# A change to a kernel

A Trainium2 kernel in Tile for eight cores. Each change is traced through the code before it is run; then its result is given, and at the end why.

## The reference

~~~python
import jax, jax.numpy as jnp
from jax import lax
import numpy as np
D_MODEL = 1024
BATCH = 1
SEQ = 1024
DEPTH = 1
CHUNK = 64
N_HEADS_SB = 8
HEAD_DIM_SB = 64
D_SB = N_HEADS_SB * HEAD_DIM_SB
N_GROUPS_SGU = 8
GROUP_DIM_SGU = 64
D_SGU = N_GROUPS_SGU * GROUP_DIM_SGU
SGU_CHUNK = 128
Q_BLOCK = 128
EPS = 1e-6
IN_WIDTHS = (D_SB, D_SB, D_SB, D_SB, D_SGU, D_SGU, D_SGU, D_MODEL, D_MODEL)
D_IN = 4 * D_SB + 3 * D_SGU + 2 * D_MODEL
kernel_name = 'stickbreak_sgu_gated_hybrid'
def rmsnorm(x, g):
    xf = x.astype(jnp.float32)
    y = xf * lax.rsqrt(jnp.mean(xf * xf, axis=-1, keepdims=True) + EPS)
    return (y * g.astype(jnp.float32)).astype(x.dtype)
def split_points():
    pts, acc = [], 0
    for w in IN_WIDTHS[:-1]:
        acc += w
        pts.append(acc)
    return pts
def stick_breaking_attention(q, k, v):
    b, s, h, dh = q.shape
    scale = dh ** -0.5
    qf = q.astype(jnp.float32).transpose(0, 2, 1, 3) * scale
    kf = k.astype(jnp.float32).transpose(0, 2, 1, 3)
    vf = v.astype(jnp.float32).transpose(0, 2, 1, 3)
    outs = []
    for start in range(0, s, Q_BLOCK):
        end = start + Q_BLOCK
        qb = qf[:, :, start:end]
        kb = kf[:, :, :end]
        vb = vf[:, :, :end]
        z = jnp.einsum('bhqd,bhkd->bhqk', qb, kb)
        t_idx = start + jnp.arange(Q_BLOCK)[:, None]
        s_idx = jnp.arange(end)[None, :]
        before = s_idx < t_idx
        log_keep = jnp.where(before, jax.nn.log_sigmoid(-z), 0.0)
        log_stick = lax.cumsum(log_keep, axis=3, reverse=True) - log_keep
        log_w = jax.nn.log_sigmoid(z) + log_stick
        w = jnp.where(before, jnp.exp(log_w), 0.0)
        outs.append(jnp.einsum('bhqk,bhkd->bhqd', w, vb))
    o = jnp.concatenate(outs, axis=2)
    return o.transpose(0, 2, 1, 3).astype(q.dtype)
def spatial_gating(u, v, ln_g, ln_b, w_s, b_s):
    b, s, g, c = v.shape
    vf = v.astype(jnp.float32)
    mu = jnp.mean(vf, axis=-1, keepdims=True)
    var = jnp.mean(jnp.square(vf - mu), axis=-1, keepdims=True)
    vn = (vf - mu) * lax.rsqrt(var + EPS) * ln_g.astype(jnp.float32) + ln_b.astype(jnp.float32)
    vn = vn.reshape(b, s // SGU_CHUNK, SGU_CHUNK, g, c)
    pos = jnp.arange(SGU_CHUNK)
    mask = (pos[None, :] // CHUNK) <= (pos[:, None] // CHUNK)
    w = jnp.where(mask[None], w_s.astype(jnp.float32), 0.0)
    mixed = jnp.einsum('gts,bnsgc->bntgc', w, vn) + b_s.astype(jnp.float32).T[None, None, :, :, None]
    return u * mixed.reshape(b, s, g, c).astype(u.dtype)
def setup_float32(seed: int = 0) -> dict:
    key = jax.random.key(0)
    ks = jax.random.split(key, 13)
    f32 = jnp.float32
    x = jax.random.normal(ks[0], (BATCH, SEQ, D_MODEL), f32)
    norm_g = 1.0 + 0.1 * jax.random.normal(ks[1], (DEPTH, D_MODEL), f32)
    w_in = jax.random.normal(ks[2], (DEPTH, D_MODEL, D_IN), f32) * D_MODEL ** -0.5
    sgu_ln_g = 1.0 + 0.1 * jax.random.normal(ks[3], (DEPTH, N_GROUPS_SGU, GROUP_DIM_SGU), f32)
    sgu_ln_b = 0.1 * jax.random.normal(ks[4], (DEPTH, N_GROUPS_SGU, GROUP_DIM_SGU), f32)
    w_spatial = jax.random.normal(ks[5], (DEPTH, N_GROUPS_SGU, SGU_CHUNK, SGU_CHUNK), f32) * SGU_CHUNK ** -0.5
    b_spatial = 1.0 + 0.1 * jax.random.normal(ks[6], (DEPTH, N_GROUPS_SGU, SGU_CHUNK), f32)
    w_up_a = jax.random.normal(ks[7], (DEPTH, D_SB, D_MODEL), f32) * D_SB ** -0.5
    w_up_b = jax.random.normal(ks[8], (DEPTH, D_SGU, D_MODEL), f32) * D_SGU ** -0.5
    w_out = jax.random.normal(ks[9], (DEPTH, D_MODEL, D_MODEL), f32) * D_MODEL ** -0.5
    final_norm_g = 1.0 + 0.1 * jax.random.normal(ks[10], (D_MODEL,), f32)
    return {'x': x, 'norm_g': norm_g, 'w_in': w_in, 'sgu_ln_g': sgu_ln_g, 'sgu_ln_b': sgu_ln_b,
            'w_spatial': w_spatial, 'b_spatial': b_spatial, 'w_up_a': w_up_a, 'w_up_b': w_up_b,
            'w_out': w_out, 'final_norm_g': final_norm_g}
def reference_float32(x, norm_g, w_in, sgu_ln_g, sgu_ln_b, w_spatial, b_spatial, w_up_a, w_up_b, w_out, final_norm_g):
    b, s, _ = x.shape
    pts = split_points()
    for l in range(DEPTH):
        h = rmsnorm(x, norm_g[l])
        proj = jnp.einsum('bsd,de->bse', h, w_in[l])
        q, k, v, z_a, u_b, v_b, z_b, g_a, g_b = jnp.split(proj, pts, axis=-1)
        y_a = stick_breaking_attention(
            q.reshape(b, s, N_HEADS_SB, HEAD_DIM_SB),
            k.reshape(b, s, N_HEADS_SB, HEAD_DIM_SB),
            v.reshape(b, s, N_HEADS_SB, HEAD_DIM_SB)).reshape(b, s, D_SB) * jax.nn.silu(z_a)
        y_b = spatial_gating(
            jax.nn.gelu(u_b).reshape(b, s, N_GROUPS_SGU, GROUP_DIM_SGU),
            jax.nn.gelu(v_b).reshape(b, s, N_GROUPS_SGU, GROUP_DIM_SGU),
            sgu_ln_g[l], sgu_ln_b[l], w_spatial[l], b_spatial[l]).reshape(b, s, D_SGU) * jax.nn.silu(z_b)
        p_a = jnp.einsum('bse,ed->bsd', y_a, w_up_a[l])
        p_b = jnp.einsum('bse,ed->bsd', y_b, w_up_b[l])
        merged = jax.nn.sigmoid(g_a) * p_a + jax.nn.sigmoid(g_b) * p_b
        x = x + jnp.einsum('bsd,de->bse', merged, w_out[l])
    return rmsnorm(x, final_norm_g)
_drawn_inputs = setup_float32
def setup_float32(seed=0):
    import zlib
    import numpy as np
    out = dict(_drawn_inputs(seed))
    spreads = {}
    factors = {'sgu_ln_g': 3.47, 'sgu_ln_b': 3.425, 'b_spatial': 2.735}
    for name, (base, spread) in spreads.items():
        noise = np.random.default_rng([zlib.crc32(name.encode()), seed]).standard_normal(out[name].shape)
        drawn = base * np.exp(spread * noise) if base else spread * noise
        out[name] = __import__('jax').numpy.asarray(drawn.astype(out[name].dtype))
    for name, factor in factors.items():
        out[name] = (out[name] * factor).astype(out[name].dtype)
    return out
def setup_inputs():
    return {k: jnp.asarray(v).astype(jnp.bfloat16) for k, v in setup_float32(0).items()}
def reference(**inputs):
    out = reference_float32(**{k: v.astype(jnp.float32) for k, v in inputs.items()})
    return jax.tree.map(lambda v: v.astype(jnp.bfloat16), out)
~~~

## The kernel

This version passes the check below.

~~~python
from contextlib import ExitStack
from concourse import mybir
import concourse.bass as bass
from concourse.libnrt import PhysicalAddress, get_dma_mask_from_physical
from concourse.replica_groups import logical_to_physical_core_id
BF = mybir.dt.bfloat16
F32 = mybir.dt.float32
ACT = mybir.ActivationFunctionType
ALU = mybir.AluOpType
ENG = mybir.EngineType
EPS = 1e-6
def input_shard_spec():
    return {}
def kernel(tc, ins, outs):
    nc = tc.nc
    x, w_in = ins["x"][0], ins["w_in"][0]
    out = outs[0][0]
    mult, add = ALU.mult, ALU.add
    pid = nc.partition_id()
    def after(inst, dep, why):
        tc.add_manual_dep(inst.ins, dep.ins.name, mybir.DependencyInfo(mybir.DependencyClass.Sync, mybir.DependencyReason.DATA), reason=why)
    with (
        tc.sbuf_pool(name="cst", bufs=1) as cst,
        tc.sbuf_pool(name="big", bufs=1) as big,
        tc.sbuf_pool(name="wk", bufs=2) as wk,
        tc.psum_pool(name="psA", bufs=3) as psA,
        ExitStack() as attention_psum,
        ExitStack() as tail_psum,
    ):
        psG = attention_psum.enter_context(tc.psum_pool(name="psG", bufs=1))
        hTo = big.tile([128, 8, 8, 16], BF, name="hTo")
        hT2 = big.tile([128, 2, 8, 512], BF, name="hT")
        hT = [hT2[:, c] for c in range(2)]
        xc_t = big.tile([128, 512], BF, name="xc_t")
        xc_s = big.tile([128, 4], F32, name="xc_s")
        xc_sr = big.tile([128, 8, 4], F32, name="xc_sr")
        yb = big.tile([128, 8, 64], BF, name="yb")
        yb_r = big.tile([128, 8, 64], BF, name="yb_r")
        ya = [big.tile([128, 4, 64], BF, name=f"ya{c}") for c in range(2)]
        ya_p = [big.tile([128, 8, 64], BF, name=f"ya_r{c}") for c in range(2)]
        ya_r = [t[0:64] for t in ya_p]
        fin = [big.tile([128, 256], BF, name=f"fin{i}") for i in range(4)]
        fin_all = hT2[:].rearrange("p c k t -> p (c k t)").rearrange("p (s d) -> p s d", s=8)
        with tc.collective(
            replica_groups=[list(range(8))],
            shared_outs=[hT2[:], xc_sr[:], yb_r[:], ya_r[0], ya_r[1]],
            sems=9,
        ) as cc, tc.manual_schedule(engines={ENG.PE, ENG.Activation, ENG.DVE, ENG.Pool, ENG.SP}):
            xt = big.tile([128, 4, 1024], BF, name="xt")
            xc = big.tile([128, 4, 128], BF, name="xc")
            wqk = big.tile([128, 8, 2, 64], BF, name="wqk")
            wn = big.tile([128, 8, 5, 64], BF, name="wn")
            def load_seg(eng, dst, seg):
                return eng.dma_start(out=dst, in_=w_in[:, bass.ds(pid * 64 + seg * 512, 64)].rearrange("(k p) c -> p k c", p=128))
            ngr = cst.tile([8, 128], BF, name="ngr")
            nc.scalar.dma_start(out=ngr[:], in_=ins["norm_g"][0].rearrange("(k p) -> k p", p=128))
            for b in range(4):
                (nc.scalar if b == 2 else nc.sync).dma_start(out=xt[:, b, :], in_=x[b * 128:(b + 1) * 128, :])
            for k in (0, 4):
                for a in range(2):
                    nc.sync.dma_start(out=wqk[:, k:k + 4, a, :], in_=w_in[k * 128:(k + 4) * 128, bass.ds(pid * 64 + a * 512, 64)].rearrange("(k p) c -> p k c", p=128))
            for s in range(5):
                if s == 0:
                    nc.sync.dma_start(out=xc[:], in_=x[512:1024, bass.ds(pid * 128, 128)].rearrange("(b p) c -> p b c", p=128))
                load_seg(nc.sync, wn[:, :, s, :], s + 2)
            wg = big.tile([128, 8, 2048], BF, name="wg")
            held = []
            wg_src = w_in[:, 3584:5632].rearrange("(k p) c -> p k c", p=128)
            warm = cst.tile([128, 1], F32, name="warm")
            wz = cst.tile([128, 512], BF, name="wz")
            nc.vector.memset(wz[:], 0.0)
            pz = psG.tile([128, 512], F32, name="pz", tag="g1")
            def keep_warm(n):
                for _ in range(n):
                    nc.tensor.matmul(pz[:], wz[:, 0:128], wz[:], start=True, stop=True)
            keep_warm(4)
            ident = cst.tile([128, 128], BF, name="ident")
            nc.gpsimd.memset(ident[:], 1.0)
            nc.gpsimd.affine_select(out=ident[:], in_=ident[:], compare_op=ALU.is_equal, fill=0.0, base=0, pattern=[[-1, 128]], channel_multiplier=1)
            epst = cst.tile([128, 1], F32, name="epst")
            nc.gpsimd.memset(epst[:], EPS)
            phalf = cst.tile([128, 8], F32, name="phalf")
            nc.gpsimd.memset(phalf[:], -0.5)
            m01 = cst.tile([128, 128], BF, name="m01")
            nc.gpsimd.memset(m01[:], 1.0)
            nc.gpsimd.affine_select(out=m01[:], in_=m01[:], compare_op=ALU.is_gt, fill=0.0, base=0, pattern=[[1, 128]], channel_multiplier=-1)
            negtri = cst.tile([128, 128], BF, name="negtri")
            nc.gpsimd.memset(negtri[:], -1.0)
            nc.gpsimd.affine_select(out=negtri[:], in_=negtri[:], compare_op=ALU.is_ge, fill=0.0, base=0, pattern=[[-1, 128]], channel_multiplier=1)
            for t in ya_p:
                nc.gpsimd.memset(t[64:128], 0.0)
            negones = cst.tile([128, 128], BF, name="negones")
            nc.gpsimd.memset(negones[:], -1.0)
            nc.scalar.activation(warm[:], epst[:], ACT.Sqrt)
            gT = cst.tile([128, 8], BF, name="gT")
            pg0 = psA.tile([128, 8], BF, name="pg0", tag="A")
            nc.tensor.transpose(pg0[:], ngr[:], ident[0:8, 0:8])
            nc.vector.tensor_copy(gT[:], pg0[:])
            gX = cst.tile([128, 8, 128], BF, name="gX")
            nc.vector.tensor_copy(gX[:, 0:4, :], gT[:, 0:4].unsqueeze(2).to_broadcast([128, 4, 128]))
            nc.scalar.activation(gX[:, 4:8, :], gT[:, 4:8].unsqueeze(2).to_broadcast([128, 4, 128]), ACT.Copy)
            gO = cst.tile([128, 1], F32, name="gO")
            nc.gpsimd.tensor_copy(gO[:], gT[:, bass.ds(pid, 1)])
            ss = cst.tile([128, 8], F32, name="ss")
            rs = cst.tile([128, 8], F32, name="rs")
            rhi = cst.tile([128, 8], BF, name="rhi")
            rsB = big.tile([128, 1024], F32, name="rsB")
            qT = big.tile([128, 1024], BF, name="qT")
            kT = big.tile([128, 1024], BF, name="kT")
            def square(b, eng):
                junk = wk.tile([128, 1024], BF, name="junk")
                if eng == "act":
                    nc.scalar.activation(junk[:], xt[:, b, :], ACT.Square, accum_out=ss[:, b:b + 1])
                else:
                    nc.vector.scalar_tensor_tensor(junk[:], xt[:, b, :], 1.0, xt[:, b, :], mult, mult, accum_out=ss[:, b:b + 1])
            def x_block(b):
                pt = psA.tile([128, 8, 128], BF, name="pt", tag="A")
                for k in range(8):
                    nc.tensor.transpose(pt[:, k, :], xt[:, b, k * 128:(k + 1) * 128], ident[:])
                nc.vector.tensor_tensor(hT[0][:, :, b * 128:(b + 1) * 128], pt[:], gX[:], mult)
            def row_scale(c):
                b4 = slice(c * 4, c * 4 + 4)
                nc.scalar.activation(rs[:, b4], ss[:, b4], ACT.Sqrt, scale=1.0 / 1024, bias=epst[:])
                nc.vector.reciprocal(rs[:, b4], rs[:, b4])
                nc.vector.tensor_copy(rhi[:, b4], rs[:, b4])
            def row_bcast(c):
                pr = psG.tile([128, 512], F32, name="pr", tag="g2")
                for b in range(4):
                    bb = c * 4 + b
                    nc.tensor.matmul(pr[:, b * 128:(b + 1) * 128], rhi[:, bb:bb + 1].to_broadcast([128, 128]), ident[:], start=True, stop=True)
                return pr
            def qk_mm(c, pq, ks, lo=0, hi=512):
                for k in ks:
                    nc.tensor.matmul(pq[:, lo:hi], wqk[:, k].rearrange("p a c -> p (a c)"), hT[c][:, k, lo:hi], start=(k == 0 and lo == 0), stop=(k == 7), skip_group_check=True)
            def qk_out(c, pq):
                cs = slice(c * 512, (c + 1) * 512)
                nc.vector.scalar_tensor_tensor(qT[0:64, cs], pq[0:64, :], 0.125, rsB[0:64, cs], mult, mult)
                for h in range(2):
                    def odd(t):
                        return t.rearrange("p (n two t) -> p n two t", two=2, t=128)[:, :, h, :]
                    nc.vector.tensor_tensor(odd(kT[h * 64:h * 64 + 64, cs]), odd(pq[64:128, :]), odd(rsB[64:128, cs]), mult)
                nc.vector.tensor_copy(qT[64:128, cs], qT[0:64, cs])
            def own_tile_mm():
                pt = psG.tile([128, 512], BF, name="pt", tag="g1")
                for b in range(4):
                    nc.tensor.transpose(pt[:, b * 128:(b + 1) * 128], xc[:, b, :], ident[:])
                nc.vector.tensor_scalar(xc_t[:], pt[:], gO[:], None, mult)
                cc.remote_dma_broadcast_einops(hT[1], xc_t[:], remote_sem=cc.sems[7], repeat="R p f -> S p R f")
                cc.wait_inc(cc.sems[7], 16, acquire=[hT[1]])
            def own_tile_sums():
                for b in range(4):
                    junk = wk.tile([128, 1024], BF, name="junk")
                    nc.scalar.activation(junk[:, 0:128], xc[:, b, :], ACT.Square, accum_out=xc_s[:, b:b + 1])
                cc.remote_dma_broadcast_einops(xc_sr[:], xc_s[:], remote_sem=cc.sems[8], repeat="R p f -> S p R f")
                cc.wait_inc(cc.sems[8], 16, acquire=[xc_sr[:]])
            lngb = cst.tile([128, 64], BF, name="lngb")
            lnbb = cst.tile([128, 64], BF, name="lnbb")
            wsp = cst.tile([128, 128], BF, name="wsp")
            bsp = cst.tile([128, 1], BF, name="bsp")
            held.append(nc.sync.dma_start(out=wsp[:], in_=ins["w_spatial"][0, bass.ds(pid, 1)].rearrange("o t s -> (o t) s")))
            nc.sync.dma_start(out=lngb[:], in_=ins["sgu_ln_g"][0, bass.ds(pid, 1), :].to_broadcast([128, 64]))
            nc.sync.dma_start(out=lnbb[:], in_=ins["sgu_ln_b"][0, bass.ds(pid, 1), :].to_broadcast([128, 64]))
            nc.sync.dma_start(out=bsp[:], in_=ins["b_spatial"][0, bass.ds(pid, 1)].rearrange("o t -> t o"))
            fg4 = cst.tile([128, 256], BF, name="fg4")
            xo = big.tile([128, 4, 256], BF, name="xo")
            x_own = x.rearrange("(g m p) (h d) -> h m p g d", g=4, m=2, h=4)[:, :, bass.ds(pid * 16, 16)]
            for q in range(4):
                for k in range(0, 8, 4):
                    nc.sync.dma_start(out=wg[:, k:k + 4, q * 512:(q + 1) * 512], in_=wg_src[:, k:k + 4, q * 512:(q + 1) * 512])
                    h, m = q, k // 4
                    if m == 0:
                        nc.sync.dma_start(out=fg4[h * 32:(h + 1) * 32, :], in_=ins["final_norm_g"].rearrange("(h d) -> h d", h=4)[h:h + 1, :].to_broadcast([32, 256]))
                    nc.sync.dma_start(out=xo[h * 32 + m * 16:h * 32 + (m + 1) * 16], in_=x_own[h, m])
            wub = big.tile([128, 4, 1024], BF, name="wub")
            wua = big.tile([128, 4, 1024], BF, name="wua")
            wo = big.tile([128, 8, 1024], BF, name="wo")
            for w, name in ((wub, "w_up_b"), (wua, "w_up_a")):
                for k in (0, 2):
                    nc.sync.dma_start(out=w[:, k:k + 2], in_=ins[name][0].rearrange("(k p) d -> p k d", p=128)[:, k:k + 2])
            wo_src = ins["w_out"][0].rearrange("(k p) d -> p k d", p=128)
            for k in range(2):
                nc.sync.dma_start(out=wo[:, k:k + 1], in_=wo_src[:, k:k + 1])
            tg = big.tile([128, 16, 128], BF, name="tg")
            def gates_mm(q):
                pg = (psG if q == 2 else psA).tile([128, 4, 128], F32, name="pg", tag="g2" if q == 2 else "A")
                for i in range(4):
                    m = q * 4 + i
                    for k in range(8):
                        nc.tensor.matmul(pg[:, i, :], wg[:, k, m * 128:(m + 1) * 128], hTo[:, k].rearrange("p m a -> p (m a)"), start=(k == 0), stop=(k == 7))
                return pg
            raw = big.tile([128, 8, 5, 64], BF, name="raw")
            def nat_mm(b, pn, lo, hi):
                for k in range(8):
                    nc.tensor.matmul(pn[:, lo:hi], hT[b // 4][:, k, b % 4 * 128:(b % 4 + 1) * 128], wn[:, k].rearrange("p a c -> p (a c)")[:, lo:hi], start=(k == 0), stop=(k == 7))
            def nat_out(b, pn):
                nc.vector.tensor_scalar(raw[:, b].rearrange("p a c -> p (a c)"), pn[:], rs[:, b:b + 1], None, mult)
            def nat_block(b):
                pn = (psG if b == 3 else psA).tile([128, 320], F32, name="pn", tag="g0" if b == 3 else "A")
                nat_mm(b, pn, 0, 320)
                nat_out(b, pn)
            groups = [
                [(1, 4, 0), (1, 5, 512), (1, 7, 896)],
                [(0, 0, 0), (0, 1, 512), (0, 3, 896)],
                [(1, 6, 0), (0, 2, 256)],
                [(1, 0, 0), (1, 1, 512)],
                [(1, 2, 0), (1, 3, 512)],
            ]
            gw = [1024, 1024, 512, 1024, 1024]
            gtag = ["g0", "g1", "g2", "g0", "g1"]
            where = {(c, j): (g, off) for g, gr in enumerate(groups) for c, j, off in gr}
            SP = [big.tile([128, gw[g]], BF, name=f"SP{g}") for g in range(5)]
            W = [big.tile([128, gw[g]], BF, name=f"W{g}") for g in range(5)]
            PS = {}
            def tstart(c, j):
                return max(j * 128, c * 512)
            def cols(t, c, j, b0, b1):
                g, off = where[(c, j)]
                o = off - tstart(c, j)
                return t[g][:, o + b0 * 128:o + b1 * 128]
            def phase1(g):
                ps = psG.tile([128, gw[g]], F32, name=f"ps{g}", tag=gtag[g])
                PS[g] = ps
                for c, j, off in groups[g]:
                    t0, t1 = tstart(c, j), (c + 1) * 512
                    half = slice(j % 2 * 64, j % 2 * 64 + 64)
                    nc.tensor.matmul(ps[:, off:off + t1 - t0], kT[half, j * 128:(j + 1) * 128], qT[half, t0:t1], start=(off % 512 == 0), stop=False, skip_group_check=True, tile_position=(j % 2 * 64, 0))
            def softplus(g):
                nc.scalar.activation(SP[g][:], PS[g][:], ACT.Softplus)
            def masks(g):
                for c, j, off in groups[g]:
                    if j * 128 >= c * 512:
                        sl = SP[g][:, off:off + 128]
                        nc.vector.tensor_mul(sl, sl, m01[:])
            R = {}
            def rsum(c, j):
                top, lo = c * 4 + 3, max(j + 2, c * 4)
                n = (top + 1 - lo) * 128
                r = big.tile([128, n], BF, name=f"R{c}_{j}")
                s1 = cols(SP, c, j + 1, lo, top + 1)
                if lo == j + 2:
                    nc.vector.tensor_add(r[:, :128], s1[:, :128], cols(SP, c, j + 2, lo, lo + 1))
                    if n > 128:
                        r1, _ = R[(c, j + 1)]
                        nc.vector.tensor_add(r[:, 128:n], s1[:, 128:n], r1[:, :n - 128])
                else:
                    r1, lo1 = R[(c, j + 1)]
                    assert lo1 == lo
                    nc.vector.tensor_add(r[:], s1, r1[:])
                R[(c, j)] = (r, lo)
            def phase2(g):
                ps = PS[g]
                for c, j, off in groups[g]:
                    top = c * 4 + 3
                    t0, t1 = tstart(c, j), (c + 1) * 512
                    n = t1 - t0
                    mm = []
                    if j < top:
                        lo = max(j + 1, c * 4)
                        if j + 1 >= c * 4:
                            mm.append((off + (j + 1) * 128 - t0, 128, negones[:], cols(SP, c, j + 1, j + 1, j + 2)))
                            lo = j + 2
                        if lo <= top:
                            r, rlo = R[(c, j)]
                            mm.append((off + lo * 128 - t0, (top + 1 - lo) * 128, negones[:], r[:, (lo - rlo) * 128:(top + 1 - rlo) * 128]))
                    mm.append((off, n, negtri[:], SP[g][:, off:off + n]))
                    for i, (o, m, l, r) in enumerate(mm):
                        nc.tensor.matmul(ps[:, o:o + m], l, r, start=False, stop=(i == len(mm) - 1), skip_group_check=True)
                nc.scalar.activation(W[g][:], ps[:], ACT.Exp)
                for c, j, off in groups[g]:
                    if j * 128 >= c * 512:
                        nc.gpsimd.affine_select(out=W[g][:, off:off + 128], in_=W[g][:, off:off + 128], compare_op=ALU.is_gt, fill=0.0, base=0, pattern=[[1, 128]], channel_multiplier=-1)
            sz = big.tile([128, 8, 2, 64], BF, name="sz")
            def av(c):
                po = (psG if c else psA).tile([128, 4, 64], F32, name="po", tag="g2" if c else "A")
                for b in range(4):
                    bb = c * 4 + b
                    for j in range(bb + 1):
                        nc.tensor.matmul(po[:, b, :], cols(W, c, j, bb, bb + 1), raw[:, j, 0, :], start=(j == 0), stop=(j == bb))
                nc.vector.tensor_tensor(ya[c][:], po[:], sz[:, c * 4:c * 4 + 4, 0, :], mult)
                cc.remote_dma_broadcast_einops(ya_r[c], ya[c][:], remote_sem=cc.sems[c], rearrange="R (S a) n c -> S (n a) R c", sizes={"a": 16})
                cc.wait_inc(cc.sems[c], 16, acquire=[ya_r[c]])
            for b in range(4):
                square(b, "act")
                x_block(b)
            keep_warm(1)
            row_scale(0)
            pq0 = psG.tile([128, 512], F32, name="pq0", tag="g0")
            for k in (0, 4):
                qk_mm(0, pq0, range(k, k + 4), 0, 384)
                qk_mm(0, pq0, range(k, k + 4), 384, 512)
            pns = [psA.tile([128, 320], F32, name=f"pn{b}", tag="A") for b in range(3)]
            own_tile_mm()
            for b in range(2):
                nat_mm(b, pns[b], 0, 64)
            pr0 = row_bcast(0)
            nc.scalar.activation(rsB[:, 0:512], pr0[:], ACT.Copy)
            own_tile_sums()
            mark = cst.tile([128, 1], F32, name="mark")
            after(held[0], nc.gpsimd.memset(mark[:], 0.0), "later loads behind the exchange of x")
            nat_mm(2, pns[2], 0, 64)
            qk_out(0, pq0)
            for lo in (64, 128, 192):
                for b in range(3):
                    nat_mm(b, pns[b], lo, lo + 64)
            phase1(1)
            for b in range(3):
                nat_mm(b, pns[b], 256, 320)
                if b < 2:
                    nat_out(b, pns[b])
            nc.vector.tensor_reduce(ss[:, 4:8], xc_sr[:].rearrange("p r b -> p b r"), axis=mybir.AxisListType.X, op=add)
            nc.scalar.activation(rs[:, 4:8], ss[:, 4:8], ACT.Sqrt, scale=1.0 / 1024, bias=epst[:])
            nat_out(2, pns[2])
            nc.vector.reciprocal(rs[:, 4:8], rs[:, 4:8])
            nc.vector.tensor_copy(rhi[:, 4:8], rs[:, 4:8])
            nat_block(3)
            pq1 = psA.tile([128, 512], F32, name="pq1", tag="A")
            qk_mm(1, pq1, range(2))
            pr1 = row_bcast(1)
            nc.scalar.activation(rsB[:, 512:1024], pr1[:], ACT.Copy)
            softplus(1)
            qk_mm(1, pq1, range(2, 8))
            qk_out(1, pq1)
            masks(1)
            own = bass.ds(pid * 16, 16)
            for c in range(2):
                nc.gpsimd.tensor_tensor(hTo[:, :, c * 4:c * 4 + 4, :], hT[c].rearrange("p k (m a) -> p k m a", a=128)[:, :, :, own], rsB[:].rearrange("p (m a) -> p m a", a=128)[:, c * 4:c * 4 + 4, own].unsqueeze(1).to_broadcast([128, 8, 4, 16]), mult)
            nat_block(4)
            nat_block(5)
            for g in (2, 0):
                phase1(g)
                softplus(g)
            pn = psA.tile([128, 320], F32, name="pn", tag="A")
            nat_mm(6, pn, 0, 320)
            masks(2)
            rsum(0, 1)
            rsum(0, 0)
            nat_out(6, pn)
            masks(0)
            rsum(1, 5)
            nat_block(7)
            rsum(1, 4)
            rsum(1, 3)
            quadm = cst.tile([128, 128], BF, name="quadm")
            nc.gpsimd.memset(quadm[:], 0.0)
            for base in range(-96, 97, 32):
                nc.gpsimd.affine_select(out=quadm[:], in_=quadm[:], compare_op=ALU.not_equal, fill=1.0, base=base, pattern=[[-1, 128]], channel_multiplier=1)
            nc.gpsimd.memset(wsp[0:64, 64:128], 0.0)
            bspf = cst.tile([128, 1], F32, name="bspf")
            nc.gpsimd.tensor_copy(bspf[:], bsp[:])
            gel = big.tile([128, 8, 2, 64], F32, name="gel")
            th = big.tile([128, 8, 2, 64], BF, name="th")
            st = big.tile([128, 8, 6], F32, name="st")
            nc.scalar.activation(gel[:, :, 1, :], raw[:, :, 3, :], ACT.Gelu_apprx_tanh)
            nc.scalar.activation(gel[:, :, 0, :], raw[:, :, 2, :], ACT.Gelu_apprx_tanh)
            nc.scalar.activation(th[:], raw[:, :, 1:5:3, :], ACT.Tanh, scale=0.5)
            for n in range(8):
                nc.vector.bn_stats(st[:, n, :], gel[:, n, 1, :])
            sm = {k: big.tile([128, 8], F32, name=f"sm_{k}") for k in ("mu", "df", "d2", "v", "v2", "v3", "rs", "nm")}
            nc.vector.tensor_add(sm["mu"][:], st[:, :, 1], st[:, :, 4])
            nc.vector.tensor_sub(sm["df"][:], st[:, :, 1], st[:, :, 4])
            nc.vector.tensor_add(sm["v"][:], st[:, :, 2], st[:, :, 5])
            nc.vector.tensor_mul(sm["d2"][:], sm["df"][:], sm["df"][:])
            nc.vector.tensor_scalar(sm["nm"][:], sm["mu"][:], 0.5, None, mult)
            nc.vector.scalar_tensor_tensor(sm["v2"][:], sm["d2"][:], 16.0, sm["v"][:], mult, add)
            nc.vector.tensor_scalar(sm["v3"][:], sm["v2"][:], 1.0 / 64, EPS, mult, add)
            nc.gpsimd.tensor_tensor(sm["rs"][:], sm["v3"][:], phalf[:], ALU.pow)
            phase2(1)
            phase2(2)
            phase2(0)
            vn = big.tile([128, 8, 64], F32, name="vn")
            vnb = big.tile([128, 8, 64], BF, name="vnb")
            sh = [128, 8, 64]
            graw = big.tile([128, 16, 128], F32, name="graw")
            def gates_raw(q):
                pg = gates_mm(q)
                nc.vector.tensor_copy(graw[:, q * 4:q * 4 + 4, :], pg[:])
            def gates_act(q):
                nc.scalar.activation(tg[:, q * 4:q * 4 + 4, :], graw[:, q * 4:q * 4 + 4, :], ACT.Tanh, scale=0.5)
            nc.vector.tensor_tensor(vn[:], gel[:, :, 1, :], sm["nm"][:].unsqueeze(2).to_broadcast(sh), ALU.subtract)
            def silu2(i):
                return nc.vector.scalar_tensor_tensor(sz[:, :, i, :], th[:, :, i, :], 1.0, raw[:, :, 1 + 3 * i, :], add, mult)
            silu2(0)
            gates_raw(0)
            wspT = cst.tile([128, 128], BF, name="wspT")
            pw = psA.tile([128, 128], BF, name="pw", tag="A")
            nc.tensor.transpose(pw[:], wsp[:], ident[:])
            nc.vector.tensor_copy(wspT[:], pw[:])
            nc.vector.tensor_tensor(vn[:], vn[:], sm["rs"][:].unsqueeze(2).to_broadcast(sh), mult)
            nc.vector.tensor_tensor(vn[:], vn[:], lngb[:].unsqueeze(1).to_broadcast(sh), mult)
            nc.vector.tensor_tensor(vnb[:], vn[:], lnbb[:].unsqueeze(1).to_broadcast(sh), add)
            gates_raw(1)
            for g in (4, 3):
                phase1(g)
                softplus(g)
            rsum(1, 2)
            rsum(1, 1)
            av(0)
            rsum(1, 0)
            pg2 = gates_mm(2)
            silu2(1)
            pm = psA.tile([128, 8, 64], F32, name="pm", tag="A")
            nc.tensor.matmul(pm[:], wspT[:], vnb[:], start=True, stop=True)
            ybt = big.tile([128, 8, 64], BF, name="ybt")
            nc.vector.scalar_tensor_tensor(ybt[:], pm[:], bspf[:], gel[:, :, 0, :], add, mult)
            yb_done = nc.vector.tensor_mul(yb[:], ybt[:], sz[:, :, 1, :])
            cc.remote_dma_broadcast_einops(yb_r[:], yb[:], remote_sem=cc.sems[2], rearrange="R (S a) n c -> S (n a) R c", sizes={"a": 16})
            cc.wait_inc(cc.sems[2], 16, acquire=[yb_r[:]])
            nc.vector.tensor_copy(graw[:, 8:12, :], pg2[:])
            for k0 in (2, 4, 6):
                d = nc.sync.dma_start(out=wo[:, k0:k0 + 2], in_=wo_src[:, k0:k0 + 2])
                after(d, yb_done, "late weights behind the exchanges")
            gates_act(0)
            gates_act(1)
            phase2(4)
            phase2(3)
            gates_act(2)
            pg3 = gates_mm(3)
            def y_t(src, n, name):
                pT = psA.tile([128, 4, n], F32, name="pT", tag="A")
                for k in range(4):
                    nc.tensor.matmul(pT[:, k, :], src[:].rearrange("p r c -> p (r c)")[:, k * 128:(k + 1) * 128], ident[:, 0:n], start=True, stop=True)
                yT = big.tile([128, 4, n], BF, name=name)
                if name != "ybT":
                    nc.scalar.activation(yT[:], pT[:], ACT.Copy)
                else:
                    nc.vector.tensor_copy(yT[:], pT[:])
                return yT
            yaT0 = y_t(ya_p[0], 64, "yaT0")
            ybT = y_t(yb_r, 128, "ybT")
            nc.scalar.activation(tg[:, 12:16, :], pg3[:], ACT.Tanh, scale=0.5)
            nc.scalar.activation(warm[:], epst[:], ACT.Sqrt)
            fgq = cst.tile([128, 256], BF, name="fgq")
            nc.gpsimd.tensor_scalar(fgq[:], fg4[:], 0.25, None, mult)
            mT = [big.tile([128, 4, 128], BF, name=f"mT{p}") for p in range(2)]
            def up(w, yT, p, ms=range(4), pu=None):
                pu = pu or psA.tile([128, 4, 64], F32, name="pu", tag="A")
                for m in ms:
                    for k in range(4):
                        nc.tensor.matmul(pu[:, m, :], w[:, k, (p * 4 + m) * 128:(p * 4 + m + 1) * 128], yT[:, k, :], start=(k == 0), stop=(k == 3))
                return pu
            def gate(pu, g0, c, p, lo=0, hi=64, m0=0, m1=4):
                mU = wk.tile([128, m1 - m0, hi - lo], BF, name=f"mU{g0}_{p}_{lo}_{m0}")
                nc.vector.scalar_tensor_tensor(mU[:], tg[:, g0 + p * 4 + m0:g0 + p * 4 + m1, c * 64 + lo:c * 64 + hi], 1.0, pu[:, m0:m1, lo:hi], add, mult)
                return mU
            def merge(p, c, u, v, lo=0, hi=64, m0=0, m1=4):
                nc.vector.tensor_add(mT[p][:, m0:m1, c * 64 + lo:c * 64 + hi], u, v)
            class Group:
                def __init__(self, i):
                    self.i = i
                    self.rows = slice(i * 32, i * 32 + 32)
                    self.d = big.tile([128, 256], F32, name=f"d{i}")
                    self.dg = big.tile([128, 256], BF if i == 2 else F32, name=f"dg{i}")
                    self.s2, self.rs = s2[:, i:i + 1], rn[:, i:i + 1]
                def start(self, whole=0):
                    self.parts = [(0, whole), (whole, 256)] if 0 < whole < 256 else [(0, 256)]
                    self.pus = []
                    self.whole = whole > 0
                    self.more()
                    self.pu = self.pus[0]
                def more(self):
                    lo, hi = self.parts[len(self.pus)]
                    pu = psT.tile([128, hi - lo], F32, name=f"pu{self.i}_{lo}", tag="T")
                    self.pus.append(pu)
                    if self.whole:
                        nc.scalar.activation(pu[:], xo[:, self.i, lo:hi], ACT.Copy, scale=4.0)
                def update(self, ks=range(8), part=slice(0, 2)):
                    for pu, (lo, hi) in list(zip(self.pus, self.parts))[part]:
                        for k in ks:
                            for h in range(4):
                                nc.tensor.matmul(pu[h * 32:(h + 1) * 32, :], mT[k // 4][:, k % 4, self.rows], wo[:, k, h * 256 + lo:h * 256 + hi], start=(k == 0 and not self.whole), stop=(k == 7), skip_group_check=self.whole, tile_position=(0, h * 32))
                def residual(self):
                    nc.vector.scalar_tensor_tensor(self.d[:], self.pu[:], 0.25, xo[:, self.i, :], mult, add)
                def square(self, eng=nc.scalar):
                    junk2 = wk.tile([128, 256], BF, name="junk2")
                    if eng is nc.scalar:
                        eng.activation(junk2[:], self.d[:], ACT.Square, accum_out=self.s2)
                    else:
                        eng.scalar_tensor_tensor(junk2[:], self.d[:], 1.0, self.d[:], mult, mult, accum_out=self.s2)
                def gain(self):
                    nc.gpsimd.tensor_mul(self.dg[:], self.d[:], fg4[:])
                def square_gain(self):
                    sq = [s2h[:, 2 * self.i - 4 + j:2 * self.i - 3 + j] for j in range(2)] if len(self.pus) > 1 else [self.s2]
                    for pu, s, (lo, hi) in zip(self.pus, sq, self.parts):
                        junk = wk.tile([128, hi - lo], BF, name=f"junk2{self.i}_{lo}")
                        nc.scalar.activation(junk[:], pu[:], ACT.Square, scale=0.25, accum_out=s)
                    for pu, (lo, hi) in zip(self.pus, self.parts):
                        nc.vector.tensor_mul(self.dg[:, lo:hi], pu[:], fgq[:, lo:hi])
                def scale(self):
                    f = fin[self.i]
                    if self.i < 2:
                        nc.scalar.activation(f[:], self.dg[:], ACT.Copy, scale=self.rs)
                    elif self.i == 2:
                        nc.vector.tensor_scalar(f[:], self.dg[:], self.rs, None, mult)
                    else:
                        nc.vector.tensor_scalar(f[:, 0:160], self.dg[:, 0:160], self.rs, None, mult)
                        nc.scalar.activation(f[:, 160:256], self.dg[:, 160:256], ACT.Copy, scale=self.rs)
            s2 = cst.tile([128, 4], BF, name="s2")
            minus = cst.tile([128, 1], F32, name="minus")
            nc.gpsimd.memset(minus[:], -1.0)
            s2h = cst.tile([128, 4], BF, name="s2h")
            rn = cst.tile([128, 4], F32, name="rn")
            def half_sum(i, j, pss=None):
                pss = pss or psS.tile([128, 2], F32, name="pss", tag="S")
                for h in range(4):
                    hs = slice(h * 32, (h + 1) * 32)
                    nc.tensor.matmul(pss[hs, 0:1], quadm[:, hs], s2h[:, 2 * i - 4 + j:2 * i - 3 + j], start=(j == 0), stop=(j == 1), skip_group_check=True, tile_position=(0, h * 32))
                return pss
            def root(lo, hi, pss=None):
                if pss is None:
                    pss = psS.tile([128, 2], F32, name="pss", tag="S")
                    nc.tensor.matmul(pss[:, 0:hi - lo], quadm[:], s2[:, lo:hi], start=True, stop=True)
                nc.scalar.activation(rn[:, lo:hi], pss[:, 0:hi - lo], ACT.Sqrt, scale=1.0 / 1024, bias=epst[:])
            def invert(lo, hi, eng=nc.vector):
                if eng is nc.vector:
                    eng.reciprocal(rn[:, lo:hi], rn[:, lo:hi])
                else:
                    eng.tensor_tensor(rn[:, lo:hi], rn[:, lo:hi], minus[:], ALU.pow)
            low = tail_psum.enter_context(nc.allow_low_precision(reason="sums of squares of quarter rows, rounded like the rows themselves"))
            A, B, C, D = (Group(i) for i in range(4))
            av(1)
            attention_psum.close()
            psT = tail_psum.enter_context(tc.psum_pool(name="psT", bufs=4))
            psS = tail_psum.enter_context(tc.psum_pool(name="psS", bufs=1))
            for p in range(2):
                uA = gate(up(wua, yaT0, p), 0, 0, p)
                uB = gate(up(wub, ybT[:, :, 0:64], p), 8, 0, p)
                merge(p, 0, uA[:], uB[:])
            lo4, hi4 = range(0, 4), range(4, 8)
            A.start(256)
            A.update(lo4)
            B.start()
            C.start(128)
            C.more()
            B.update(lo4)
            A.update(hi4)
            A.square_gain()
            B.update(hi4)
            yaT1 = y_t(ya_p[1], 64, "yaT1")
            B.residual()
            root(0, 1)
            invert(0, 1)
            pB0 = up(wub, ybT[:, :, 64:128], 0)
            uB0 = gate(pB0, 8, 1, 0)
            B.gain()
            B.square()
            A.scale()
            D.start(160)
            pA0 = psA.tile([128, 4, 64], F32, name="pu", tag="A")
            pB1 = up(wub, ybT[:, :, 64:128], 1, range(1))
            up(wua, yaT1, 0, pu=pA0)
            uA0 = gate(pA0, 0, 1, 0, 0, 32)
            merge(0, 1, uA0[:], uB0[:, :, 0:32], 0, 32)
            up(wub, ybT[:, :, 64:128], 1, range(1, 2), pB1)
            root(1, 2)
            up(wub, ybT[:, :, 64:128], 1, range(2, 4), pB1)
            invert(1, 2, nc.gpsimd)
            D.more()
            B.scale()
            uB1 = gate(pB1, 8, 1, 1)
            pA1 = [psA.tile([128, 4, 64], F32, name="pu", tag="A") for _ in range(2)]
            for i in range(2):
                up(wua, yaT1, 1, range(2 * i, 2 * i + 2), pA1[i])
            def part(i, lo):
                return gate(pA1[i], 0, 1, 1, lo, lo + 32, 2 * i, 2 * i + 2)
            def put(i, lo, u):
                merge(1, 1, u[:], uB1[:, 2 * i:2 * i + 2, lo:lo + 32], lo, lo + 32, 2 * i, 2 * i + 2)
            us = [part(i, 0) for i in range(2)]
            for i in range(2):
                put(i, 0, us[i])
            uA0 = gate(pA0, 0, 1, 0, 32, 64)
            us = [part(0, 32)]
            merge(0, 1, uA0[:], uB0[:, :, 32:64], 32, 64)
            us.append(part(1, 32))
            for i in range(2):
                put(i, 32, us[i])
            first, last = slice(0, 1), slice(1, 2)
            C.update(lo4)
            C.update(hi4)
            C.square_gain()
            D.update(range(0, 3), first)
            rC = half_sum(2, 0)
            D.update(range(3, 6), first)
            root(2, 3, half_sum(2, 1, rC))
            D.update(range(6, 8), first)
            D.update(range(8), last)
            invert(2, 3)
            C.scale()
            D.square_gain()
            root(3, 4, half_sum(3, 1, half_sum(3, 0)))
            invert(3, 4)
            D.scale()
            for arm in tc.SwitchCoreId([ENG.Pool, ENG.SP], n=128):
                rank = arm.logical % 8
                first = arm.logical - rank
                phys = [logical_to_physical_core_id(first + r, arm.node_id_4) for r in range(8)]
                masks_in = [get_dma_mask_from_physical(p, phys[0]) for p in phys]
                to = PhysicalAddress.from_phys(phys[0], node_id=arm.node_id_4)
                for i in range(4):
                    parts = [(fin_all[i * 32:(i + 1) * 32, rank, h * 256:(h + 1) * 256], fin[i][h * 32:(h + 1) * 32, :]) for h in range(4)]
                    if rank == 0:
                        for o, f in parts:
                            nc.gpsimd.tensor_copy(o, f)
                    else:
                        pieces = [([bass.Src(f)], [bass.Dst(o, rid=to.rid, pnc=to.pnc, write_sem=cc.sems[3 + i].sem)]) for o, f in parts]
                        cc.remote_dma_fused([bass.RemoteDMATransfer(dma_engine_mask=masks_in[rank], pieces=pieces)])
                if rank == 0:
                    orow = out.rearrange("(m s a) d -> m a s d", m=8, s=8)
                    for i in range(4):
                        cc.wait_inc(cc.sems[3 + i], sum(m.bit_count() for m in masks_in[1:]), acquire=[fin_all[i * 32:(i + 1) * 32, 1:8]])
                        for m in (2 * i, 2 * i + 1):
                            nc.sync.dma_start(out=orow[m], in_=fin_all[m * 16:(m + 1) * 16])
~~~

## The check

Each version is built for the chip and then run in the instruction-level simulator with its race detector on. The run must end, and the outputs must be finite and agree with the reference within bounds. A version can fail by a data race, a semaphore race, a deadlock, NaN or inf, wrong values, a read of memory that it has not written, or a refusal by the build. The simulator fills memory that was never written with NaN and refuses most reads of bytes that still belong to an earlier tile. Tile gives a tile its slot at its first write; tiles of one tag take their slots in the order in which the code first writes them, while other ready work may be reordered; a deadlock over slots is found when the kernel is built. The race detector takes semaphore waits and drains, with what follows from them, as order. Queue order serves between TensorE's matmuls and transposes, except in the row-tile case below; on another engine it does not order a compute instruction's write after an earlier compute instruction's read, whatever the distance. It also counts as data races, when nothing orders them, two engines on one PSUM bank and 32-partition quadrant, reads included; two matmuls from different row tiles of one tiling mode into one bank and quadrant; and two Pool instructions in which different Q7 cores both read or both write the same 16 partitions, the cores being counted from each operand's start partition. A wait on an engine's compute instruction covers its earlier compute instructions. Most reads of SBUF or PSUM bytes last written under another tensor's name are refused, padding included.

## Change 1, to the kernel above

~~~diff
--- before.py
+++ after.py
@@ -432,11 +432,11 @@
             fgq = cst.tile([128, 256], BF, name="fgq")
             nc.gpsimd.tensor_scalar(fgq[:], fg4[:], 0.25, None, mult)
             mT = [big.tile([128, 4, 128], BF, name=f"mT{p}") for p in range(2)]
-            def up(w, yT, p, ms=range(4), pu=None):
+            def up(w, yT, p, ms=range(4), pu=None, m0=0):
                 pu = pu or psA.tile([128, 4, 64], F32, name="pu", tag="A")
                 for m in ms:
                     for k in range(4):
-                        nc.tensor.matmul(pu[:, m, :], w[:, k, (p * 4 + m) * 128:(p * 4 + m + 1) * 128], yT[:, k, :], start=(k == 0), stop=(k == 3))
+                        nc.tensor.matmul(pu[:, m - m0, :], w[:, k, (p * 4 + m) * 128:(p * 4 + m + 1) * 128], yT[:, k, :], start=(k == 0), stop=(k == 3))
                 return pu
             def gate(pu, g0, c, p, lo=0, hi=64, m0=0, m1=4):
                 mU = wk.tile([128, m1 - m0, hi - lo], BF, name=f"mU{g0}_{p}_{lo}_{m0}")
@@ -459,7 +459,8 @@
                     self.pu = self.pus[0]
                 def more(self):
                     lo, hi = self.parts[len(self.pus)]
-                    pu = psT.tile([128, hi - lo], F32, name=f"pu{self.i}_{lo}", tag="T")
+                    pool, tag = (psA, "A") if self.i == 3 else (psT, "T")
+                    pu = pool.tile([128, hi - lo], F32, name=f"pu{self.i}_{lo}", tag=tag)
                     self.pus.append(pu)
                     if self.whole:
                         nc.scalar.activation(pu[:], xo[:, self.i, lo:hi], ACT.Copy, scale=4.0)
@@ -495,8 +496,6 @@
                         nc.vector.tensor_scalar(f[:, 0:160], self.dg[:, 0:160], self.rs, None, mult)
                         nc.scalar.activation(f[:, 160:256], self.dg[:, 160:256], ACT.Copy, scale=self.rs)
             s2 = cst.tile([128, 4], BF, name="s2")
-            minus = cst.tile([128, 1], F32, name="minus")
-            nc.gpsimd.memset(minus[:], -1.0)
             s2h = cst.tile([128, 4], BF, name="s2h")
             rn = cst.tile([128, 4], F32, name="rn")
             def half_sum(i, j, pss=None):
@@ -510,11 +509,8 @@
                     pss = psS.tile([128, 2], F32, name="pss", tag="S")
                     nc.tensor.matmul(pss[:, 0:hi - lo], quadm[:], s2[:, lo:hi], start=True, stop=True)
                 nc.scalar.activation(rn[:, lo:hi], pss[:, 0:hi - lo], ACT.Sqrt, scale=1.0 / 1024, bias=epst[:])
-            def invert(lo, hi, eng=nc.vector):
-                if eng is nc.vector:
-                    eng.reciprocal(rn[:, lo:hi], rn[:, lo:hi])
-                else:
-                    eng.tensor_tensor(rn[:, lo:hi], rn[:, lo:hi], minus[:], ALU.pow)
+            def invert(lo, hi):
+                nc.vector.reciprocal(rn[:, lo:hi], rn[:, lo:hi])
             low = tail_psum.enter_context(nc.allow_low_precision(reason="sums of squares of quarter rows, rounded like the rows themselves"))
             A, B, C, D = (Group(i) for i in range(4))
             av(1)
@@ -544,33 +540,34 @@
             B.gain()
             B.square()
             A.scale()
-            D.start(160)
             pA0 = psA.tile([128, 4, 64], F32, name="pu", tag="A")
             pB1 = up(wub, ybT[:, :, 64:128], 1, range(1))
             up(wua, yaT1, 0, pu=pA0)
-            uA0 = gate(pA0, 0, 1, 0, 0, 32)
-            merge(0, 1, uA0[:], uB0[:, :, 0:32], 0, 32)
+            uA0 = [gate(pA0, 0, 1, 0, lo, lo + 32) for lo in (0, 32)]
+            merge(0, 1, uA0[0][:], uB0[:, :, 0:32], 0, 32)
             up(wub, ybT[:, :, 64:128], 1, range(1, 2), pB1)
             root(1, 2)
             up(wub, ybT[:, :, 64:128], 1, range(2, 4), pB1)
-            invert(1, 2, nc.gpsimd)
+            pA1 = [psT.tile([128, 2, 64], F32, name=f"pA1{i}", tag="T") for i in range(2)]
+            for i in range(2):
+                up(wua, yaT1, 1, range(2 * i, 2 * i + 2), pA1[i], 2 * i)
+            D.start(160)
             D.more()
+            uB1 = [gate(pB1, 8, 1, 1, 0, 32)]
+            invert(1, 2)
             B.scale()
-            uB1 = gate(pB1, 8, 1, 1)
-            pA1 = [psA.tile([128, 4, 64], F32, name="pu", tag="A") for _ in range(2)]
-            for i in range(2):
-                up(wua, yaT1, 1, range(2 * i, 2 * i + 2), pA1[i])
             def part(i, lo):
-                return gate(pA1[i], 0, 1, 1, lo, lo + 32, 2 * i, 2 * i + 2)
+                mU = wk.tile([128, 2, 32], BF, name=f"mV{i}_{lo}")
+                nc.vector.scalar_tensor_tensor(mU[:], tg[:, 4 + 2 * i:6 + 2 * i, 64 + lo:96 + lo], 1.0, pA1[i][:, :, lo:lo + 32], add, mult)
+                return mU
             def put(i, lo, u):
-                merge(1, 1, u[:], uB1[:, 2 * i:2 * i + 2, lo:lo + 32], lo, lo + 32, 2 * i, 2 * i + 2)
+                merge(1, 1, u[:], uB1[lo // 32][:, 2 * i:2 * i + 2, :], lo, lo + 32, 2 * i, 2 * i + 2)
             us = [part(i, 0) for i in range(2)]
             for i in range(2):
                 put(i, 0, us[i])
-            uA0 = gate(pA0, 0, 1, 0, 32, 64)
-            us = [part(0, 32)]
-            merge(0, 1, uA0[:], uB0[:, :, 32:64], 32, 64)
-            us.append(part(1, 32))
+            merge(0, 1, uA0[1][:], uB0[:, :, 32:64], 32, 64)
+            uB1.append(gate(pB1, 8, 1, 1, 32, 64))
+            us = [part(i, 32) for i in range(2)]
             for i in range(2):
                 put(i, 32, us[i])
             first, last = slice(0, 1), slice(1, 2)
@@ -579,10 +576,12 @@
             C.square_gain()
             D.update(range(0, 3), first)
             rC = half_sum(2, 0)
-            D.update(range(3, 6), first)
+            D.update(range(3, 4), first)
+            D.update(range(0, 3), last)
             root(2, 3, half_sum(2, 1, rC))
-            D.update(range(6, 8), first)
-            D.update(range(8), last)
+            D.update(range(3, 4), last)
+            D.update(hi4, first)
+            D.update(hi4, last)
             invert(2, 3)
             C.scale()
             D.square_gain()
~~~

### Trace

1. The diff, hunk by hunk.
   - `up` gains `m0=0` and writes `pu[:, m - m0, :]`.
   - `Group.more` takes group 3's tiles from `psA`, tag "A", in place of `psT`, tag "T".
   - `minus` and its memset go. `invert` becomes a DVE reciprocal only.
   - Tail: `D.start(160)` moves later. `uA0` becomes two half gates issued together. `pA1` becomes two `[128, 2, 64]` tiles of `psT`. `uB1` becomes a list of two half gates. `part` makes its own `mV{i}_{lo}` tile. `put` indexes `uB1[lo // 32]`. The merge at columns 32 to 64 now precedes `part(0, 32)`.
   - `D.update` is split into other ranges of k around `root(2, 3, ...)`.

2. `up` with `m0`. For i=0, ms is 0,1 and the written indices are 0,1. For i=1, ms is 2,3 with `m0=2`, again 0,1. The weight columns still use `(p * 4 + m)`, so blocks 4 to 7 are read. Each index fits `[128, 2, 64]`. Other calls use m0=0. In bounds.

3. `part`. The old gate read `tg[:, 0+4+2i : 0+4+2i+2, 64+lo:64+lo+32]`. The new one reads `tg[:, 4 + 2 * i:6 + 2 * i, 64 + lo:96 + lo]`, which is the same. `pA1[i][:, :, lo:lo + 32]` is `[128, 2, 32]`, as is `mU`. In `put`, `uB1[0]` serves lo=0 and `uB1[1]` lo=32, and the second is appended before the puts at 32. Shapes agree.

4. Does anything still use `minus` or `invert`'s third argument? Calls are now `invert(0, 1)`, `invert(1, 2)`, `invert(2, 3)`, `invert(3, 4)`. `phalf` serves the only remaining pow. Nothing dangling.

5. Slots of tag "T" (4): A's 256 columns, B, C's two halves. `pA1[0]` and `pA1[1]` then need two. A's tile is last read in `A.square_gain()`, B's in `B.residual()`, both earlier in the code on Activation and DVE, and neither waits on `pA1`. So two slots come free before PE reaches `pA1`. No cycle here.

6. Slots of tag "A" (3), by first writes in the tail from `yaT1`'s pT on: `yaT1`'s pT, `pB0`, `pB1` (written before `pA0`), `pA0`, `pu3_0`, `pu3_160`. `pA0` can take pT's slot after the `yaT1` copy. `pu3_0` can take `pB0`'s after the `uB0` gate. `pu3_160` can take `pA0`'s, since both `uA0` gates precede `D.start(160)`. Suppose it instead waited for `pB1`, last read by `uB1.append(gate(pB1, 8, 1, 1, 32, 64))`. The DVE line up to there needs `root(1, 2)`, which is before `D.more()` on Activation, and PE's `pA1`. It needs nothing Activation issues after `D.more()`. Hence no deadlock on either assignment.

7. D's order of k: first part 0-2, 3, 4-7; last part 0-2, 3, 4-7. All eight k appear once per part, and `stop=(k == 7)` comes last. `half_sum(2, 0)` and `half_sum(2, 1, rC)` keep their order. Complete.

8. What does group 3 accumulate onto? `D.start(160)` makes `whole` true, so Activation writes `pu[:] = 4 * xo`, and every matmul has `start=(k == 0 and not self.whole)`, that is False. The seed survives only where the written-bits are set. The Trainium skill's PSUM page states that ScalarE writes neither set nor clear these bits, and that a matmul without the first flag adds where the bit is set and overwrites where it is clear. The bank's history now decides.

9. History of the old T banks. They follow the closed `psG`, whose five banks carried g0 (2), g1 (2) and g2 (1). `ps3` and `ps4` start at offsets 0 and 512 with full 512-column matmuls, so all bits of g0 and g1 end set. A and C sit on set bits if `psT` covers those four banks, which its opening before `psS` suggests. B starts once per quadrant with 256 columns, so columns 0-255 end set. D's previous places behind A and B therefore had set bits for 160 and 96 columns.

10. History of the new A banks. `pB0` is written by `up` with `start=(k == 0)` for each m. The first flag clears the whole 2 KiB bank over the quadrants written, here all four, since 128 weight columns give 128 output partitions. Trips:
    - m=0 clears all, then sets columns 0-63.
    - m=1 clears all, then sets 64-127.
    - m=2 clears all, then sets 128-191.
    - m=3 clears all, then sets 192-255; its k=1..3 add.
    At the end only columns 192-255 have bits set. `pA0` runs m=0..3 likewise, `pB1` ends with m=3 too, and pT of `y_t` ends with k=3 on columns 192-255.

11. Does any assignment of the three slots give D a bank with bits set at its columns? `pu3_0` uses columns 0-159 of its bank, `pu3_160` columns 0-95 of its. Every candidate predecessor leaves 0-191 clear. No start=True matmul touches the banks between the seed and `D.update`. So no slot choice helps.

12. Run `D.update(range(0, 3), first)`. At k=0, h=0..3 writes each quadrant's 160 columns with the bit clear: overwrite, and `4 * xo` is gone. k=1..7 add onto the product. The last part does the same at its k=0 over 96 columns. `square_gain` then squares `0.25 * merged@w_out` without x, and `dg` and `rn` for group 3 come from that. The values are finite.

13. Size: x is unit normal and is the whole residual term of those rows. One quarter of the output rows lacks it and is normalised with the wrong root. No rounding bound would cover that.

14. Weighing. Slots, shapes and update ranges close. The seed's loss follows on every schedule, with ordered accesses, so no race precedes it. The forecast is finite but wrong rows in group 3.

Verdict before the run: it gives wrong values (chance of passing: 4 in 100).

### Result

The version gave wrong values.

~~~text
AssertionError: relative error 4.234778e-01 > 2e-2
assert 0.4234778135426108 < 0.02
~~~

## Trying a fix

Steps 8 to 12 found it: the moved tiles `pu3_0` and `pu3_160` get their seed `4 * xo` over clear written-bits, so k=0 overwrites it. The 4.234778e-01 against 2e-2 is the size of error that group 3's lost residual gives. Bits must be set before seeding.

~~~diff
--- before.py
+++ after.py
@@ -464,4 +464,5 @@
                     self.pus.append(pu)
                     if self.whole:
+                        nc.tensor.matmul(pu[:], wz[:, 0:128], wz[:, 0:hi - lo], start=True, stop=True)
                         nc.scalar.activation(pu[:], xo[:, self.i, lo:hi], ACT.Copy, scale=4.0)
                 def update(self, ks=range(8), part=slice(0, 2)):
~~~

The zero matmul sets the bits of all columns in four quadrants, whatever the bank held; the seed then overwrites its zeros and every update adds. It covers groups 0, 2 and 3. New risk: PE takes these slots first and may wait for earlier readers. Those readers, `uB1.append(...)` included, need nothing PE issues later, so a deadlock is unlikely. `wz` is still live, and no PSUM bank is added. Chance of passing: 91 in 100.

The patched version passed the check.

The pass confirms that D's seed survives in `psA` once its columns are flagged; the patched version was not run on a chip. The failing message names no rows, and the size of error that the lost residual alone gives was not computed: the number fits the cause, and the pass bears it out. The patch cures the fault and keeps the change whole. It adds five matmuls, one per seeded tile, and each Activation seed now waits for PE. The three for groups 0 and 2 rest on no failure, and no run tested them apart from group 3's two.

## Why change 1 failed

The rule is the Trainium skill's PSUM page: ScalarE writes leave the written-bits alone, and an unflagged matmul adds only where a bit is set. Before the change D followed A and B in `psT`, on columns whose bits earlier flagged matmuls had left set. The seed rested on that history and on no line of `more`. By the same page, a chip would drop the seed too.

The trace in hindsight. Steps 10 to 12 decided it and hold: they traced the bits column by column and showed that no choice of slot saves the seed. Step 9 rested partly on a guess, that `psT` covers the g0 and g1 banks ("suggests"), and no printed line gives the addresses; in the patched version A, C and D no longer depend on it. The exact slots in step 6 stay open, but step 11 makes them immaterial to the lost seed. The failing run reached the comparison, which bears out the absence of a deadlock.

To carry over. When a PSUM tile seeded by ScalarE or VectorE with anything but 0 and accumulated without a first flag moves to another pool or tag, trace which columns the earlier matmuls in every candidate bank left with bits set, or flag the tile's own columns before the seed. A short flagged matmul leaves the rest of its bank clear on the quadrants that it writes.
